# A change to a kernel

A Trainium2 kernel in Tile. Each change is traced through the code before it is run; then its result is given, and at the end why.

## The inputs

From the reference program:

~~~python
D_MODEL = 1024
BATCH = 1
SEQ = 256
DEPTH = 1
DEC_BATCH = 1
DEC_SEQ = 1024
PAST_LEN = 128
N_META = 16
GRID_W = 64
HEAD_DIM = 64
ATTN_WIDTH = D_MODEL // 2
N_Q_HEADS = ATTN_WIDTH // HEAD_DIM
N_KV_HEADS = N_Q_HEADS // 4
Q_PER_KV = N_Q_HEADS // N_KV_HEADS
KV_WIDTH = N_KV_HEADS * HEAD_DIM
FOURIER_WIDTH = D_MODEL // 2
N_FOURIER_GROUPS = 4
FOURIER_GROUP = FOURIER_WIDTH // N_FOURIER_GROUPS
D_FF = -(-(8 * D_MODEL) // (3 * 256)) * 256
IN_WIDTH = ATTN_WIDTH + 2 * KV_WIDTH + FOURIER_WIDTH + 2 * D_MODEL
ROPE_AXIS_DIM = HEAD_DIM // 2
ROPE_THETA = 10000.0
Q_BLOCK = 128
EPS = 1e-6
kernel_name = "hybrid_fnet_gqa_axial_rope_encoder"
_drawn_inputs = setup_inputs
def setup_inputs(seed: int = 0) -> dict:
    key = jax.random.key(seed)
    ks = jax.random.split(key, 14)
    def w(k, shape, fan_in, extra=1.0):
        return jax.random.normal(k, shape, jnp.float32) * (fan_in ** -0.5) * extra
    def gain(k, shape):
        return 1.0 + 0.02 * jax.random.normal(k, shape, jnp.float32)
    return {
        "x_prompt": jax.random.normal(ks[0], (BATCH, SEQ, D_MODEL), jnp.float32),
        "x_sample": jax.random.normal(ks[1], (DEC_BATCH, DEC_SEQ, D_MODEL), jnp.float32),
        "meta_tokens": jax.random.normal(ks[2], (N_META, D_MODEL), jnp.float32),
        "norm_mix_g": gain(ks[3], (DEPTH, D_MODEL)),
        "w_in": w(ks[4], (DEPTH, D_MODEL, IN_WIDTH), D_MODEL),
        "q_norm_g": gain(ks[5], (DEPTH, HEAD_DIM)),
        "k_norm_g": gain(ks[6], (DEPTH, HEAD_DIM)),
        "w_attn_o": w(ks[7], (DEPTH, ATTN_WIDTH, D_MODEL), ATTN_WIDTH),
        "w_four_o": w(ks[8], (DEPTH, FOURIER_WIDTH, D_MODEL), FOURIER_WIDTH),
        "w_out": w(ks[9], (DEPTH, D_MODEL, D_MODEL), D_MODEL),
        "norm_ffn_g": gain(ks[10], (DEPTH, D_MODEL)),
        "w_ffn_in": w(ks[11], (DEPTH, D_MODEL, 2 * D_FF), D_MODEL),
        "w_ffn_out": w(ks[12], (DEPTH, D_FF, D_MODEL), D_FF),
        "final_norm_g": gain(ks[13], (D_MODEL,)),
    }
def setup_inputs(seed=0):
    import zlib
    import numpy as np
    out = dict(_drawn_inputs(seed))
    spreads = {}
    factors = {'norm_mix_g': 6.827,
     'q_norm_g': 8.0,
     'k_norm_g': 8.0,
     'norm_ffn_g': 4.168,
     'final_norm_g': 2.739}
    for name, (base, spread) in spreads.items():
        noise = np.random.default_rng([zlib.crc32(name.encode()), seed]).standard_normal(out[name].shape)
        drawn = base * np.exp(spread * noise) if base else spread * noise
        out[name] = __import__('jax').numpy.asarray(drawn.astype(out[name].dtype))
    for name, factor in factors.items():
        out[name] = (out[name] * factor).astype(out[name].dtype)
    return out
~~~

## The kernel

This version passes the check below. Parts that the changes do not touch are left out, as marked.

~~~python
from collections import deque
import numpy as np
import concourse.bacc as bacc
import concourse.bass as bass
import concourse.tile as tile
from concourse import mybir
F32 = mybir.dt.float32
F32R = mybir.dt.float32r
AF = mybir.ActivationFunctionType
ALU = mybir.AluOpType
AX = mybir.AxisListType
PSUM = bass.MemoryType.PSUM
# ... lines 13 to 16 left out
N_META = 16
# ... lines 18 to 20 left out
NKV = 2
# ... lines 22 to 25 left out
SEQ_P = 256
LS = SEQ_S + N_META
LP = SEQ_P + N_META
SCALE = HD ** -0.5
CH_N = (512, 512, 256)
# ... lines 31 to 41 left out
QSTART = 22
KVSTART = 60
# ... lines 44 to 55 left out
class Slots:
# ... lines 57 to 64 left out
    def get(self, name, dtype=F32, where=""):
        best = []
        if self.free:
            best.append((self.free[0][0] + (1 << 30) * (where == "t"), 2, None))
        if where != "s":
            for i, (dt, _, parts) in self.open.items():
                if dt == dtype and parts:
                    best.append((parts[0][0], 0, i))
            if self.free3:
                best.append((self.free3[0][0] + (1 << 29), 1, None))
        _, kind, i = min(best, key=lambda b: b[:2])
        if kind == 2:
            i = self.free.popleft()[1]
            return Slot(("s", i), self.tile(f"slot{i}", 1, dtype, name))
        if kind == 1:
            when, i = self.free3.popleft()
            self.open[i] = dtype, self.tile(f"three{i}", 3, dtype, name), deque((when, j) for j in range(3))
        _, t, parts = self.open[i]
        j = parts.popleft()[1]
        return Slot(("p", i, j), t[:, j * SLOT : (j + 1) * SLOT])
# ... lines 85 to 87 left out
    def put(self, *slots):
        for s in slots:
            self.clock += 1
            kind, i = s.i[:2]
            if kind == "s":
                self.free.append((self.clock, i))
            elif kind == "t":
                self.free3.append((self.clock, i))
            else:
                parts = self.open[i][2]
                parts.append((self.clock, s.i[2]))
                if len(parts) == 3:
                    del self.open[i]
                    self.free3.append((self.clock, i))
# ... lines 102 to 108 left out
def f32(ap):
    return ap.bitcast(F32)
def run_all(gen):
    for _ in gen:
        pass
def weave(main, side, share):
    debt, live = 0.0, True
    for cost in main:
        debt += cost * share
        while live and debt > 0:
            try:
                debt -= next(side)
            except StopIteration:
                live = False
    return live
class Filler:
    def __init__(self, gen):
        self.gen, self.debt, self.live = gen, 0.0, True
    def __call__(self, cost):
        self.debt += cost
        while self.live and self.debt > 0:
            try:
                self.debt -= next(self.gen)
            except StopIteration:
                self.live = False
    def rest(self):
        if self.live:
            run_all(self.gen)
def chain(*gens):
    for g in gens:
        yield from g
class Kernel:
    def __init__(self, tc, nc, a, o, pools):
        self.tc, self.nc, self.a, self.o = tc, nc, a, o
        self.const, self.small, self.dram, big = pools
        self.later = None
        self.sl = Slots(big, N_SLOTS, N_TRIPLES)
# ... lines 146 to 151 left out
        self.gates = [
            [self.dram.tile([P, n], F32, name=f"gate{u}_{i}") for i, n in enumerate(CH_N)]
# ... lines 154 to 158 left out
        self.a_d = [[self.dram.tile([512, n], F32, name=f"a_d{i}{x}") for x in range(2)] for i, n in enumerate(CH_N)]
        self.f_d = self.dram.tile([516, NL], F32, name="f_d")
        self.fo_d = [self.dram.tile([P, 1280], F32, name=f"fo_d{i}") for i in range(8)]
    def split(self, src, n, name, lo_engine=None, where=""):
        nc = self.nc
        hi, lo = self.sl.get(name + "h", F32R, where), self.sl.get(name + "l", F32R, where)
        nc.scalar.copy(hi[:, :n], src[:, :n])
        (lo_engine or nc.gpsimd).tensor_tensor(lo[:, :n], src[:, :n], f32(hi[:, :n]), op=ALU.subtract)
        return hi, lo
    def load_split(self, srcs, n, name, lo_engine=None, where=""):
        raw = self.sl.get(name, F32, where)
        self.nc.sync.dma_start(raw[:, :n], srcs)
        hi, lo = self.split(raw, n, name, lo_engine, where)
        self.sl.put(raw)
        return hi, lo
    def three(self, out, pairs, first=True, last=True):
        mm = self.nc.tensor.matmul
        n = len(pairs)
        for i, ((sh, slo), (mh, ml)) in enumerate(pairs):
            mm(out, sh, mh, start=first and i == 0, stop=False)
            mm(out, sh, ml, start=False, stop=False)
            mm(out, slo, mh, start=False, stop=last and i == n - 1)
    def rstd(self, ss, n, scale, eps, name):
# ... lines 182 to 184 left out
        nc.gpsimd.tensor_scalar(r[:p, 0, :n], ss, scale, eps, op0=ALU.mult, op1=ALU.add)
        nc.gpsimd.tensor_tensor(r[:p, 1, :n], r[:p, 0, :n], self.mhalf[:p, :n], op=ALU.pow)
        return r[:, 1, :]
    def norm(self, x, out, g, rows=P, name=""):
# ... lines 189 to 192 left out
        if g is None:
            nc.vector.tensor_scalar(out[:rows, :D], x[:rows, :D], r[:rows, 0:1], None, op0=ALU.mult)
            return
        nc.vector.scalar_tensor_tensor(
            out[:rows, :D], x[:rows, :D], r[:rows, 0:1], g[:rows, :D], op0=ALU.mult, op1=ALU.mult
# ... lines 198 to 212 left out
    def free_hT(self, t):
        self.sl.put(*t["hi"], *t["lo"])
# ... lines 215 to 219 left out
    def transpose_pair(self, hs, t, off, ps, name, tag="tr"):
# ... lines 221 to 231 left out
    def gained(self, t, ks, lo, hi, pt):
        n = hi - lo
        for part in range(2):
            for j, k in enumerate(ks):
# ... lines 236 to 239 left out
                else:
                    self.nc.vector.scalar_tensor_tensor(l, src, g, f32(h), op0=ALU.mult, op1=ALU.subtract)
    def stage_a(self, ps):
        nc, a, sl = self.nc, self.a, self.sl
        order = [(0, 0), (0, 256), (2, 0), (1, 0), (1, 256)]
        loaded = {}
        def load(i):
            if i >= len(order):
                return
            c, off = order[i]
            src = a["x_prompt"] if c == 2 else a["x_sample"]
            base = off if c == 2 else c * 512 + off
            xs = []
            for j in range(2):
                x = sl.get("x")
                nc.sync.dma_start(x[:, :D], src[base + j * P : base + (j + 1) * P, :])
                xs.append(x)
            loaded[i] = xs
        wf = []
        def load_w():
            if len(wf) < 4:
                wf.append(self.load_split(a["w_f"][len(wf)], D, "wf", nc.vector))
        E = mybir.EngineType
        self.hT = [None, None, None]
        self.fT = [sl.get(f"fT{g}") for g in range(4)]
        self.fTp = [sl.get(f"fTp{g}") for g in range(2)]
        def tiles(i):
            c, off = order[i]
            if self.hT[c] is None:
                self.hT[c] = self.new_hT(c, "hT", 272)
            hs = []
            for x in loaded.pop(i):
# ... lines 272 to 274 left out
                hs.append(h)
            run_all(self.transpose_pair(hs, self.hT[c], off, ps, f"x{i}"))
            sl.put(*hs)
        def meta():
            self.norm(xm, hm, None, N_META, "m")
            pt = ps.tile([P, 512], F32, tag="tr", name="mtr")
            for k in range(KD):
                nc.tensor.transpose(
                    pt[:, k * N_META : (k + 1) * N_META], hm[:N_META, k * P : (k + 1) * P], self.ident[:N_META, :N_META]
                )
            self.gained(self.hT[2], range(KD), 256, 272, pt)
            sl.put(xm, hm)
        def fgemm(c, lo, hi):
            n = hi - lo
            for g in range(4):
                wh, wl = wf[g]
                pf = ps.tile([P, 512], F32, tag="mm", name=f"f{c}_{g}")
                self.three(
                    pf[:, :n],
                    [
                        ((wh[:, k * P : (k + 1) * P], wl[:, k * P : (k + 1) * P]), self.hpair(self.hT[c], k, lo, hi))
# ... lines 296 to 298 left out
                if c < 2:
                    b = N_META + 512 * c + lo
                    nc.scalar.copy(self.fT[g][:, b : b + n], pf[:, :n])
                else:
                    b = (g % 2) * 272
                    fp = self.fTp[g // 2]
                    nc.scalar.copy(fp[:, b + N_META : b + 272], pf[:, :256])
                    nc.vector.tensor_copy(fp[:, b : b + N_META], pf[:, 256:272])
                    nc.vector.tensor_copy(self.fT[g][:, :N_META], pf[:, 256:272])
        load(0)
# ... lines 309 to 314 left out
        with self.tc.manual_schedule(engines={E.PE, E.Activation, E.DVE, E.Pool}):
            x0, x1 = loaded.pop(0)
# ... lines 317 to 319 left out
            nc.vector.scalar_tensor_tensor(
                h1[:, :D], x1[:, :D], 1.0, x1[:, :D], op0=ALU.mult, op1=ALU.mult, accum_out=ss[:, 1:2]
            )
            pg = ps.tile([P, 512], F32, tag="mm", name="gain")
            nc.tensor.transpose(pg[:, :KD], rows[:KD, :P], self.ident[:KD, :KD])
            nc.vector.tensor_copy(self.gcol[:], pg[:, :KD])
            for x, h, i in ((x0, h0, 0), (x1, h1, 1)):
                r = self.rstd(ss[:, i : i + 1], 1, 1.0 / D, EPS, f"x0{i}")
                nc.vector.tensor_scalar(h[:, :D], x[:, :D], r[:, 0:1], None, op0=ALU.mult)
            wf.append(self.split(raw, D, "wf"))
            sl.put(raw, x0, x1, rows)
            self.hT[0] = self.new_hT(0, "hT")
            run_all(self.transpose_pair([h0, h1], self.hT[0], 0, ps, "x0"))
            sl.put(h0, h1)
        load_w()
        load(1)
# ... lines 336 to 338 left out
        load(2)
        xm, hm = sl.get("xm"), sl.get("hm")
        nc.sync.dma_start(xm[:N_META, :D], a["meta_tokens"])
        fgemm(0, 0, 256)
        tiles(2)
        meta()
        load(3)
        fgemm(0, 256, 512)
        tiles(3)
        load(4)
        fgemm(2, 0, 272)
        tiles(4)
        fgemm(1, 0, 512)
# ... lines 352 to 360 stand in the diff
                raws[i] = sl.get("wg")
                nc.sync.dma_start(raws[i][:, :D], a["w_g"][order[i]])
        def need(i, half):
            if i >= len(order):
                return
            if half == 0:
                units[i] = sl.get("wgh", F32R), sl.get("wgl", F32R)
            hi, lo = units[i]
            s = slice(half * 512, (half + 1) * 512)
            nc.scalar.copy(hi[:, s], raws[i][:, s])
            lo_engine.tensor_tensor(lo[:, s], raws[i][:, s], f32(hi[:, s]), op=ALU.subtract)
            if half:
# ... lines 373 to 379 stand in the diff
                work()
            else:
                self.later.append(work)
        load(0)
        need(0, 0)
        need(0, 1)
        load(1)
# ... lines 387 to 394 stand in the diff
                for k in range(KD):
                    s = slice(k * P, (k + 1) * P)
                    self.three(
                        pg[:, :n], [((wh[:, s], wl[:, s]), self.hpair(self.hT[c], k, 0, n))], k == 0, k == KD - 1
                    )
                    if c == chunks[0] and k == 1:
                        do(lambda i=i: need(i + 1, 0))
                    if c == chunks[0] and k == 4:
                        do(lambda i=i: (need(i + 1, 1), load(i + 2)))
                    if k == KD - 1:
                        do(lambda u=u, c=c, n=n, pg=pg: out(u, c, n, pg))
                    yield 3 * n / 2.4
            sl.put(wh, wl)
    def fourier(self, ps):
        nc, a, sl = self.nc, self.a, self.sl
        E = [sl.get(f"fe{j}") for j in range(2)]
        O = [sl.get(f"fo{j}") for j in range(2)]
        Ep, Op = sl.get("fep"), sl.get("fop")
        def fold(src, b, L, e, eb, o, ob, eng):
            h = L // 2
            eng.tensor_tensor(
                e[:, eb + 1 : eb + h], src[:, b + 1 : b + h], src[:, b + L - 1 : b + h : -1], op=ALU.add
            )
            eng.tensor_tensor(
                o[:, ob + 1 : ob + h], src[:, b + 1 : b + h], src[:, b + L - 1 : b + h : -1], op=ALU.subtract
# ... lines 420 to 423 left out
        for g in range(4):
            b = (g % 2) * 521
            fold(self.fT[g], 0, LS, E[g // 2], b, O[g // 2], b, nc.vector)
            fold(self.fTp[g // 2], (g % 2) * 272, LP, Ep, g * 137, Op, g * 137, nc.vector)
# ... lines 428 to 431 left out
        def chan(seq):
# ... lines 433 to 436 left out
            for j in range(nt):
# ... lines 438 to 452 left out
                for base, w, src in ((0, 64, ev[:, :, :64]), (256, 1, ev[:, :, 64:65])):
                    hv = u.v(4, w, b + base)[:m]
                    lv = u.v(4, w, b + 260 + base)[:m]
                    nc.scalar.copy(hv, src)
                    nc.vector.tensor_tensor(lv, src, f32(hv), op=ALU.subtract)
                b = (j % 2) * 512
                u = uo[j // 2]
                nc.scalar.copy(u[:m, b : b + 256], po[:m, :256])
                nc.vector.tensor_tensor(u[:m, b + 256 : b + 512], po[:m, :256], f32(u[:m, b : b + 256]), op=ALU.subtract)
# ... lines 462 to 479 left out
        def u_of(kind, p, uu, j, m):
            if kind == "e":
                return u_e(uu, j, m, p, 0), u_e(uu, j, m, p, 1)
            if kind == "o":
                return u_o(uu, j, m, p, 0), u_o(uu, j, m, p, 1)
            return u_4(uu, j, m, 0), u_4(uu, j, m, 1)
        def store(kind, p, st, lo, n):
            row = {"e": p * P, "o": 256 + p * P, "4": 512}[kind]
            m = 4 if kind == "4" else P
            nc.sync.dma_start(self.f_d[row : row + m, lo : lo + n], st[:m, :n])
        ms = [P, 9]
        for kind, p in kinds:
            rows = 4 if kind == "4" else P
            pf = ps.tile([P, 512], F32, tag="mm", name=f"fp{kind}{p}")
            tb = 2 * NLP if kind == "o" else 0
            self.three(
                pf[:rows, :NLP],
                [
                    (u_of(kind, p, up, j, m), (tp[j][:m, tb : tb + NLP], tp[j][:m, tb + NLP : tb + 2 * NLP]))
# ... lines 499 to 501 left out
            st = self.small.tile([P, 512], F32, tag="stage", name=f"fps{kind}{p}")
            nc.vector.tensor_copy(st[:rows, :NLP], pf[:rows, :NLP])
            store(kind, p, st, NLS, NLP)
# ... lines 505 to 513 left out
        for i, (kind, p) in enumerate(kinds):
            if i == 1:
                tab("s")
            rows = 4 if kind == "4" else P
            tt = tabs["s" if kind == "o" else "c"]
            st = sl.get("fst")
            for half in range(2):
                pf = ps.tile([P, 512], F32, tag="mm", name=f"fs{kind}{p}{half}")
                b = half * 260
                self.three(
                    pf[:rows, :260],
                    [
                        (u_of(kind, p, us, j, m), (tt[j][:m, b : b + 260], tt[j][:m, 520 + b : 520 + b + 260]))
# ... lines 527 to 548 left out
        nc, sl = self.nc, self.sl
# ... lines 550 to 581 left out
    def kv_pass(self, ps):
        nc, a, sl = self.nc, self.a, self.sl
# ... lines 584 to 636 left out
    def q_pass(self, ps):
        nc, a, sl = self.nc, self.a, self.sl
# ... lines 639 to 642 left out
        for c, off, rows, t in self.TILES[:10]:
# ... lines 644 to 654 left out
            def post(t=t, qs=qs):
                qT = sl.get("qT")
                for half in range(2):
                    pt = ps.tile([P, 512], F32, tag="tr", name=f"qtr{t}{half}")
                    for i in range(4):
                        b = (half * 4 + i) * P
                        nc.tensor.transpose(pt[:, i * P : (i + 1) * P], f32(qs[:, b : b + P]), self.ident[:])
                    (nc.scalar.copy if half else nc.vector.tensor_copy)(qT[:, half * 512 : (half + 1) * 512], pt[:])
# ... lines 663 to 672 left out
    def attention(self, ps, tiles, tag_s, tag_v):
        nc, sl = self.nc, self.sl
        units = [(t, g) for t in tiles for g in range(NKV)]
# ... lines 676 to 682 left out
        class Second:
            def __init__(me, t, g, ps4, slots):
# ... lines 685 to 687 left out
                me.keys.append((self.V[10], N_META, n * P))
# ... lines 689 to 691 left out
            def turn(me):
# ... lines 693 to 697 left out
                nc.scalar.copy(pT[:rows, :512], pt[:rows, :])
                nc.vector.tensor_tensor(pT[:rows, 512:1024], pt[:rows, :], f32(pT[:rows, :512]), op=ALU.subtract)
                if len(late) == 2:
                    product()
                late.append((me, me.j, pT))
# ... lines 703 to 706 left out
        def product():
# ... lines 708 to 719 left out
            nc.scalar.copy(aos[:, :512], me.pv[:])
# ... lines 721 to 729 left out
        def turns(k):
            for me, ready in list(queue):
# ... lines 732 to 738 left out
        for i, (t, g) in enumerate(units):
            if g == 0:
                load_q(tiles.index(t) + 1)
            if t < 8:
                seq, L, cuts = "s", LS, (0, 264, 776, LS)
            else:
                seq, L, cuts = "p", LP, (0, LP)
            per = SLOT // L
            ps4, slots = [], []
            for h in range(4):
                hq = q[t][:, (4 * g + h) * P : (4 * g + h + 1) * P]
                if S is None or t < 8:
                    S = ps.tile([P, 1536], F32, tag=tag_s, name=f"S{t}{g}{h}")
                base = 248 if t < 8 else (4 * i + h) % 3 * 512
                for lo, hi in zip(cuts, cuts[1:]):
# ... lines 754 to 759 left out
                nc.vector.tensor_reduce(nb, S[:, base : base + L], axis=AX.X, op=ALU.max, negate=True)
# ... lines 761 to 763 left out
                if h % per == 0:
                    slots.append(sl.get("p"))
                p = slots[-1][:, (h % per) * L : (h % per + 1) * L]
                self.last_exp = nc.scalar.activation(p, S[:, base : base + L], AF.Exp, bias=nb, accum_out=total)
                yield "end" if i + 1 == len(units) else seq, 0, False
                def scale(p=p, rc=rc, total=total):
                    nc.vector.reciprocal(rc, total)
                    nc.vector.tensor_scalar(p, p, rc, None, op0=ALU.mult)
                ps4.append(p)
                turns(1)
                yield "end" if i + 1 == len(units) else seq, 0 if queue else 1000, True
                n += 1
            if g == NKV - 1:
                sl.put(q.pop(t))
                if t == tiles[-1]:
                    sl.put(*self.kv_slots[:6])
            queue.append((Second(t, g, ps4, slots), n + 1))
        scale()
        while queue:
            for half in range(2):
                turns(half)
                yield "drain", 0, True
            n += 1
        while late:
            product()
# ... lines 789 to 795 stand in the diff
            else:
                self.later.append(work)
        def load(i):
            if i < 8:
# ... lines 800 to 805 stand in the diff
            w = raws.pop(i)
            vec = nc.vector.tensor_tensor
            vec(w[:, :256], w[:, :256], w[:, 512:768], op=ALU.add)
            vec(w[:, 256:512], w[:, 768:1024], w[:, 256:512], op=ALU.subtract)
            u = units[i] = sl.get("wmf2", F32R)
            nc.scalar.copy(u[:, :512], w[:, :512])
            vec(u[:, 512:1024], w[:, :512], f32(u[:, :512]), op=ALU.subtract)
            sl.put(w)
        raw = [sl.get("fr") for _ in range(4)]
        for k, r in enumerate(raw):
            nc.sync.dma_start(r[:, :NL], self.f_d[k * P : (k + 1) * P, :])
        tails = [(sl.get("x64r"), sl.get("x64", F32R), self.f_d[512:516, :], NL, 32)]
        tails.append((sl.get("y64r"), sl.get("y64", F32R), a["w_64"], D, 64))
# ... lines 819 to 822 left out
        load(0)
        yield 0
        fh, fl = [], []
        def part(r):
            h, l = sl.get("fh", F32R), sl.get("fl", F32R)
            nc.scalar.copy(h[:, :NL], r[:, :NL])
            nc.gpsimd.tensor_tensor(l[:, :NL], r[:, :NL], f32(h[:, :NL]), op=ALU.subtract)
            sl.put(r)
            fh.append(h)
            fl.append(l)
        def tail(r, t, n, lo):
            for b in (0, 32, 64):
                nc.scalar.copy(t[b : b + 4, :n], r[b : b + 4, :n])
            x = slice(lo, lo + 4)
# ... lines 837 to 842 stand in the diff
        x64, y64 = tails[0][1], tails[1][1]
        for r in raw:
            do(lambda r=r: part(r))
        yield 1500
        for i in range(8):
            for half in range(2):
                c = slice(half * HL, (half + 1) * HL)
                pp = []
                for odd in range(2):
                    pm = self.mm[0].tile([P, 512], F32, tag=self.mm[1], name=f"fo{i}{half}{odd}")
                    if odd == 0:
                        nc.tensor.matmul(
                            pm[:, :HL], y64[:68, i * P : (i + 1) * P], x64[:68, c], start=True, stop=False
                        )
                    for k in range(2 * odd, 2 * odd + 2):
                        u = units[i]
                        w = u[:, k * P : (k + 1) * P], u[:, 512 + k * P : 512 + (k + 1) * P]
                        self.three(
                            pm[:, :HL], [(w, (fh[k][:, c], fl[k][:, c]))], odd == 1 and k == 2, k % 2 == 1
                        )
# ... lines 863 to 869 stand in the diff
                    nc.scalar.copy(st[:, 512 : 512 + HL], pp[1][:, :HL])
                    spans = [(1, HL, LS, 0, 0)]
                    if half:
                        spans = [(1 + HL, NLS - HL, LS, 0, 0), (1, NLP, LP, NLS - HL, SEQ_S)]
# ... lines 874 to 888 stand in the diff
        do(lambda: sl.put(*fh, *fl, x64, y64))
    def load_af(self, c):
        nc, sl = self.nc, self.sl
        n = CH_N[c]
        per = 1024 // n
        out = self.af[c] = []
        pieces = [(self.a_d[c], j) for j in range(4 // per)]
        loaded = {}
        def load(i):
            if i == len(pieces):
                return
            srcs, j = pieces[i]
            loaded[i] = [sl.get("af") for _ in srcs]
            for src, raw in zip(srcs, loaded[i]):
                nc.sync.dma_start(
                    raw.v(per, n), src[:][j * per * P : (j + 1) * per * P, :].rearrange("(k p) n -> p k n", p=P)
                )
        load(0)
        yield 1
        for i in range(len(pieces)):
            load(i + 1)
            raws = loaded.pop(i)
            if len(raws) == 2:
                r, x = (r[:, :1024] for r in raws)
                nc.vector.tensor_tensor(r, r, x, op=ALU.add)
            out.append(self.split(raws[0], 1024, "af", nc.vector, "t"))
            sl.put(*raws)
            yield 1
# ... lines 917 to 983 stand in the diff
                if i % per == 0:
                    where = "s" if c else "t"
                    mh.append(sl.get(f"mh{c}", F32R, where))
                    ml.append(sl.get(f"ml{c}", F32R, where))
                pm = self.mm[0].tile([P, 512], F32, tag=self.mm[1], name=f"m{c}{i}")
                for k in range(4):
                    w = hl[:, k * P : (k + 1) * P], hl[:, 512 + k * P : 512 + (k + 1) * P]
                    mv = tuple(af[c][k // per][x][:, (k % per) * n : (k % per + 1) * n] for x in range(2))
# ... lines 992 to 1003 stand in the diff
    def w_out(self, tiles, ps, then=None, apart=False):
        nc, a, sl = self.nc, self.a, self.sl
        units = {}
        def need(i):
            if i < 8 and i not in units:
                engine = nc.vector if i in DVELO else nc.gpsimd
                units[i] = self.load_split(a["w_out"][i], 1024, "wo", engine, "s")
        def left(t, k):
            c = t // 4
            n = CH_N[c]
# ... lines 1014 to 1023 left out
        def add(t, half, acc):
            X = self.X[t][:, half * 512 : (half + 1) * 512]
            nc.vector.tensor_tensor(X, X, acc[:], op=ALU.add)
            if half:
                nc.sync.dma_start(self.x_d[t][:], self.X[t][:, :D])
        need(0)
        yield 0
        for half in range(2):
            acc = [
                ps[0].tile([P, 512], F32, tag="out" if i < 4 else "in", name=f"wo{t}{half}")
                for i, t in enumerate(tiles)
            ]
            if half and apart:
                need(7)
                next(then)
                for ti, t in enumerate(tiles):
                    for kk in range(4):
                        product(acc[ti], t, kk, units[4 + kk])
                        yield 1300
                    add(t, half, acc[ti])
                for kk in range(4):
                    sl.put(*units.pop(4 + kk))
                continue
            for kk in range(4):
                i = half * 4 + kk
                need(i + 1)
                if apart and kk >= 2:
                    need(i + 3)
# ... lines 1052 to 1057 left out
                if i == 7:
                    next(then)
                w = units.pop(i)
# ... lines 1061 to 1064 left out
            for ti, t in enumerate(tiles):
                add(t, half, acc[ti])
# ... lines 1067 to 1079 left out
    def h2_norm(self, tiles, gf):
        for t in tiles:
            if t not in self.h2:
                h = self.h2[t] = self.sl.get("h2", F32, "s")
                self.norm(self.X[t], h, gf, P, f"n2{t}")
                self.sl.put(self.X.pop(t))
    def second_norm(self, u, v, chunk, off, gf, ps):
        nc, sl = self.nc, self.sl
        self.h2_norm((u, v), gf)
        hs = [self.h2.pop(t) for t in (u, v)]
        yield LAG
        def turn(i, half):
            pt = ps.tile([P, 512], F32, tag="in", name=f"h2{u}{i}{half}")
            for k in range(4):
                kk = 4 * half + k
                nc.tensor.transpose(pt[:, k * P : (k + 1) * P], hs[i][:, kk * P : (kk + 1) * P], self.ident[:])
            return pt[:]
        def put(op, src):
            if (chunk, op) not in self.left:
                self.left_op(chunk, op)
            h, l, n, bh, bl = self.left[chunk, op]
            hv, lv = (x.v(4, n, b)[:, :, off : off + P] for x, b in ((h, bh), (l, bl)))
            sv = src.rearrange("p (k c) -> p k c", k=4)
            nc.scalar.copy(hv, sv)
            nc.vector.tensor_tensor(lv, sv, f32(hv), op=ALU.subtract)
# ... lines 1105 to 1112 left out
        nc.scalar.copy(a21, p21)
        s1 = add(hs[1][:, :512], a21, p22, ALU.subtract)
        put(1, s1)
        yield 2000
        s2 = add(hs[0][:, :512], s1, p11, ALU.subtract)
        put(3, s2)
        yield 1000
        put(4, add(a21, p11, a21, ALU.subtract))
# ... lines 1121 to 1127 left out
    def ffn_units(self):
        nc, a, sl = self.nc, self.a, self.sl
        raws = {}
        def load(e, x):
            if e < len(STEPS):
                raw = raws[e, x] = sl.get("wi", F32, "s")
                nc.sync.dma_start(raw[:, :1024], a["w_fi"][2 * STEPS[e][0] + x])
        def add(out, x, y):
            nc.vector.tensor_tensor(out, x, y, op=ALU.add)
        load(0, 0)
# ... lines 1138 to 1163 left out
    def ffn_in(self, ps, units, side, then):
        nc, sl = self.nc, self.sl
        s0, s1, s2 = (sl.get(f"sc{i}", F32, "s") for i in range(3))
        scratch = [(s1[:, 0:384], s1[:, 384:768], s0[:, 0:768], s2[:, 0:768])]
        ahead = deque()
        def need(n):
            while len(ahead) < n:
                w = next(units, None)
                if w is None:
                    return
                ahead.append(w)
        vec = nc.vector.tensor_tensor
        p5, gate = {}, {}
        for e, (f, chunks) in enumerate(STEPS):
# ... lines 1178 to 1239 left out
    def ffn_out(self, ps):
        nc, a, sl = self.nc, self.a, self.sl
# ... lines 1242 to 1244 left out
        order = [(j, k) for j in range(7) for k in ks]
        raws, left, right, w, loaded, late = {}, {}, {}, {}, set(), deque()
        def load(i):
            if i >= len(order) or i in loaded:
                return
            loaded.add(i)
            j, k = order[i]
            raws[i] = sl.get("act")
            nc.sync.dma_start(raws[i][:, :640], self.act_d[j][k][:])
            if j < 2:
                w[k, j] = sl.get("wfo")
                nc.sync.dma_start(w[k, j][:, :D], a["w_fo"][k + j * NH])
        def add(out, x, y):
            vec(out, x, y, op=ALU.add)
        def need(i):
            if i >= len(order) or i in left:
                return
            j, k = order[i]
            b11, b12 = w[k, 0][:, :512], w[k, 0][:, 512:1024]
            if j > 1:
                b21, b22 = w[k, 1][:, :512], w[k, 1][:, 512:1024]
            if j == 1:
                add(b11, b11, b12)
            if j == 3:
                add(b11, b11, b22)
            if j == 4:
                add(b12, b12, b22)
            src = (b11, b11, b21 if j > 1 else None, b11, b12, b22 if j > 1 else None, b21 if j > 1 else None)[j]
            raw = raws.pop(i)
            left[i] = [sl.get("act2", F32R) for _ in range(2)]
            for x, (lo, n) in zip(left[i], ((0, 384), (384, 256))):
                nc.scalar.copy(x[:, :n], raw[:, lo : lo + n])
                vec(x[:, n : 2 * n], raw[:, lo : lo + n], f32(x[:, :n]), op=ALU.subtract)
            sl.put(raw)
            r = right[i] = sl.get("wfo2", F32R)
            nc.scalar.copy(r[:, :512], src)
            vec(r[:, 512:1024], src, f32(r[:, :512]), op=ALU.subtract)
            if j == 4:
                add(b21, b21, b11)
                sl.put(w[k, 0])
            if j == 6:
                sl.put(w[k, 1])
# ... lines 1287 to 1294 left out
        def product(acc, i, t, lo=0, hi=512):
            r = right[i]
            self.three(
                acc[:, : hi - lo],
                [(cols(i, t), (r[:, lo:hi], r[:, 512 + lo : 512 + hi]))],
                order[i][1] == ks[0],
                order[i][1] == ks[-1],
            )
        X = {}
        def load_x(half):
            for t in halves[half]:
# ... lines 1306 to 1311 left out
        for i in range(3):
            load(i)
        for i in range(2):
            need(i)
        yield
        u2, t5 = parts(), parts()
        for j in range(7):
            acc = {}
            for kk in range(NH):
                i = j * NH + kk
                lead = LEAD[j]
                for x in range(lead + 2):
                    load(i + x)
                for x in range(lead + 1):
                    need(i + x)
# ... lines 1327 to 1336 left out
                if j < 6:
                    sl.put(*left.pop(i), right.pop(i))
# ... lines 1339 to 1356 left out
    def ffn_sum(self, j, t, acc, X, halves, u2, t5, gl, late):
        vec = self.nc.vector.tensor_tensor
        x1, x2 = (X.get(h[t]) for h in halves)
        if j == 0:
            self.nc.scalar.copy(u2[t], acc[:])
        elif j == 1:
            self.nc.scalar.copy(t5[t], acc[:])
# ... lines 1364 to 1367 left out
        elif j == 3:
            vec(u2[t], u2[t], acc[:], op=ALU.add)
            vec(t5[t], t5[t], u2[t], op=ALU.subtract)
        elif j == 4:
            v = x2[:, 512:1024]
            vec(v, v, acc[:], op=ALU.subtract)
            vec(v, v, t5[t], op=ALU.add)
            vec(u2[t], u2[t], acc[:], op=ALU.add)
        elif j == 5:
# ... lines 1377 to 1379 left out
            late.append((halves[0][t], x1))
# ... lines 1381 to 1388 left out
    def finish_part(self, t, X, y, p, gl):
# ... lines 1390 to 1395 left out
        def gain(lo, hi):
            nc.vector.tensor_tensor(X[:, lo:hi], X[:, lo:hi], gl[:, lo:hi], op=ALU.mult)
        if i:
            gain(*THIRDS[i - 1])
        if i == 2:
# ... lines 1401 to 1403 left out
            nc.vector.tensor_scalar(y[:, :512], X[:, :512], r[:, 0:1], None, op0=ALU.mult)
# ... lines 1405 to 1408 left out
        y = self.sl.get("y")
        self.norm(X, y, gl, P, f"fin{t}")
        self.store(t, y, 0, D, self.nc.sync)
        self.sl.put(y, X)
    def psum(self, name, tags):
        return PsumPools(self.tc, name, tags)
    def build(self):
        sl = self.sl
        with self.psum("pa", {"tr": 3, "mm": 4}) as ps:
# ... lines 1418 to 1437 stand in the diff
        units = self.ffn_units()
        w1 = self.w_out((4, 6, 5, 7), ps_e, units, True)
        w02 = self.w_out((0, 2, 1, 3, 8, 9), ps_e, w1)
        m12 = self.merge([1, 2], w02)
        m0 = self.merge([0], m12)
        with self.psum("pd", {"S": (1, 1536), "tr": 2, "pv": 1, "g": 2}) as ps:
            E = mybir.EngineType
            self.mm = ps, "g"
            with self.tc.manual_schedule(engines={E.PE, E.Activation, E.DVE}):
                later = self.later = deque()
                for kind, more, slack in self.attention(ps, [8, 9] + list(range(8)), "S", "pv"):
                    while slack and later:
                        later.popleft()()
                    gates(self.FILL[kind] + more)
                while later:
                    later.popleft()()
                self.later = None
            af = self.load_af(0)
            next(af)
            gates(1300)
            next(m0)
# ... lines 1459 to 1466 stand in the diff
            run_all(m0)
            run_all(m12)
            gf = self.load_gain("norm_ffn_g")
            run_all(w02)
            self.left, self.h2 = {}, {}
            pairs = [self.second_norm(u, v, i >= 3, i % 3 * P, gf, ps) for i, (u, v) in enumerate(PAIRS)]
            early = chain(*pairs[:3])
            with self.tc.manual_schedule(engines={E.PE}):
                weave(w1, early, 1.0)
                run_all(early)
# ... lines 1477 to 1479 left out
            self.ffn_in(ps, units, chain(*pairs[3:]), out)
            run_all(out)
# ... lines 1482 to 1499 left out
def tables():
# ... lines 1501 to 1505 left out
    def pos(L, nt, ls):
        n = np.arange(nt * P)[:, None]
        ang = 2 * np.pi * ((n * ls[None]) % L) / L
        keep = (n <= L // 2) * (L ** -0.5)
        return np.cos(ang) * keep, np.sin(ang) * keep
    for s, x in zip("cs", pos(LS, 5, np.arange(1, 521))):
        t["pos_" + s] = np.concatenate(parts(x), axis=1).reshape(5, P, 1040)
    cp, sp = pos(LP, 2, np.arange(1, NLP + 1))
# ... lines 1514 to 1522 left out
    t["rope_m"] = rope(np.full(N_META, -1), np.arange(N_META))
    return {k: np.ascontiguousarray(v, dtype=np.float32) for k, v in t.items()}
def layout(x_prompt, x_sample, meta_tokens, norm_mix_g, w_in, q_norm_g, k_norm_g, w_attn_o, w_four_o, w_out,
# ... lines 1526 to 1528 left out
    def units(m):
# ... lines 1530 to 1546 left out
    ug, uu = units(wfi[:, :D_FF]), units(wfi[:, D_FF:])
    d = {
# ... lines 1549 to 1555 left out
        "w_f": units(w[:, 768:1280]),
        "w_g": units(w[:, 1280:]),
        "w_q": rows(w[:, :512], 2),
        "w_kv": rows(w[:, 512:768], 4),
        "w_ma": units(A(w_attn_o)[0]),
        "w_mf": units(fa),
        "w_64": w4[:, 64],
        "w_mb": units(fb),
# ... lines 1564 to 1568 left out
def kernel(**inputs):
# ... lines 1570 to 1573 left out
    a = {k: nc.dram_tensor(k, v.shape, F32, kind="ExternalInput").ap() for k, v in arrays.items()}
    o = {
        "y_prompt": nc.dram_tensor("y_prompt", (SEQ_P, D), F32, kind="ExternalOutput").ap(),
        "y_sample": nc.dram_tensor("y_sample", (SEQ_S, D), F32, kind="ExternalOutput").ap(),
    }
    with tile.TileContext(nc) as tc:
        with (
            tc.tile_pool(name="const", bufs=1) as const,
            tc.tile_pool(name="small", bufs=2) as small,
            tc.tile_pool(name="dram", bufs=1, space=DRAM) as dram,
            tc.tile_pool(name="big", bufs=1) as big,
# ... lines 1585 to 1589 left out
~~~

## The check

Each version is built for the chip and then run in the instruction-level simulator with its race detector on. The run must end, and the outputs must be finite and agree with the reference within bounds. A version can fail by a data race, a semaphore race, a deadlock, NaN or inf, wrong values, a read of memory that it has not written, or a refusal by the build. The simulator fills memory that was never written with NaN and refuses most reads of bytes that still belong to an earlier tile. Tile gives a tile its slot at its first write; tiles of one tag take their slots in the order in which the code first writes them, while other ready work may be reordered; a deadlock over slots is found when the kernel is built.

## Change 1, to the kernel above

~~~diff
--- before.py
+++ after.py
@@ -352,9 +352,8 @@
         for h, l in wf:
             sl.put(h, l)
     FILL = {"s": 640, "p": 400, "end": 640, "drain": 900}
-    def gate_gen(self, chunks, lo_engine, then=None):
+    def gate_gen(self, order, chunks, lo_engine):
         nc, a, sl = self.nc, self.a, self.sl
-        order = list(range(16))
         raws, units = {}, {}
         def load(i):
             if i < len(order):
@@ -373,7 +372,10 @@
                 sl.put(raws.pop(i))
         def out(u, c, n, pg):
             st = self.small.tile([P, 512], F32, tag="stage", name=f"gs{u}_{c}")
-            nc.scalar.copy(st[:, :n], pg[:, :n])
+            if u < 8:
+                nc.scalar.copy(st[:, :n], pg[:, :n])
+            else:
+                nc.scalar.activation(st[:, :n], pg[:, :n], AF.Sigmoid)
             nc.scalar.dma_start(self.gates[u][c][:], st[:, :n])
         def do(work):
             if self.later is None:
@@ -387,8 +389,6 @@
         yield 0
         for i, u in enumerate(order):
             wh, wl = units.pop(i)
-            if then and i == 14:
-                next(then)
             for c in chunks:
                 n = CH_N[c]
                 pg = self.mm[0].tile([P, 512], F32, tag=self.mm[1], name=f"g{u}_{c}")
@@ -789,7 +789,9 @@
         sl.put(*self.kv_slots[6:])
     def fourier_out(self):
         nc, a, sl = self.nc, self.a, self.sl
-        raws, units = {}, {}
+        self.free_hT(self.hT[1])
+        self.free_hT(self.hT[2])
+        raws, units, gates = {}, {}, {}
         def do(work):
             if self.later is None:
                 work()
@@ -800,6 +802,12 @@
                 raws[i] = sl.get("wmf")
                 nc.sync.dma_start(raws[i][:, :512], a["w_mf"][i])
                 nc.sync.dma_start(raws[i][:, 512:1024], a["w_mb"][i])
+        def load_gates(i):
+            if i < 8:
+                gates[i] = sl.get("fg"), sl.get("fgp")
+                for c in range(3):
+                    b, n = 512 * (c % 2), CH_N[c]
+                    nc.sync.dma_start(gates[i][c // 2][:, b : b + n], self.gates[8 + i][c][:])
         def need(i):
             if i >= 8:
                 return
@@ -837,6 +845,7 @@
             nc.gpsimd.tensor_tensor(t[x, :n], r[x, :n], f32(t[x, :n]), op=ALU.subtract)
             sl.put(r)
         load(1)
+        load_gates(0)
         do(lambda: need(0))
         for r, t, _, n, lo in tails:
             do(lambda r=r, t=t, n=n, lo=lo: tail(r, t, n, lo))
@@ -863,7 +872,7 @@
                         yield 3 * HL / 2.2
                     pp.append(pm)
                 if half == 0:
-                    do(lambda i=i: (need(i + 1), load(i + 2)))
+                    do(lambda i=i: (need(i + 1), load(i + 2), load_gates(i + 1)))
                 def out(i=i, half=half, pp=pp):
                     st, sd = sl.get("fst"), sl.get("fsd")
                     nc.scalar.copy(st[:, :HL], pp[0][:, :HL])
@@ -874,15 +883,23 @@
                     for l, n, L, b, t0 in spans:
                         skip = max(0, N_META - l)
                         x, y = st[:, b : b + n], st[:, 512 + b : 512 + b + n]
-                        nc.gpsimd.tensor_tensor(sd[:, b + skip : b + n], x[:, skip:], y[:, skip:], op=ALU.add)
-                        t = t0 + l + skip - N_META
-                        nc.sync.dma_start(self.fo_d[i][:, t : t + n - skip], sd[:, b + skip : b + n])
+                        d = sd[:, b + skip : b + n]
+                        nc.gpsimd.tensor_tensor(d, x[:, skip:], y[:, skip:], op=ALU.add)
+                        g = gates[i][L == LP]
+                        t = l + skip - N_META
+                        nc.gpsimd.tensor_tensor(d, d, g[:, t : t + n - skip], op=ALU.mult)
+                        t += t0
+                        nc.sync.dma_start(self.fo_d[i][:, t : t + n - skip], d)
                         n -= l + n - 1 == L // 2
                         d = sd[:, 512 + b : 512 + b + n]
                         nc.gpsimd.tensor_tensor(d, x[:, n - 1 :: -1], y[:, n - 1 :: -1], op=ALU.subtract)
-                        t = t0 + L - (l + n - 1) - N_META
+                        t = L - (l + n - 1) - N_META
+                        nc.gpsimd.tensor_tensor(d, d, g[:, t : t + n], op=ALU.mult)
+                        t += t0
                         nc.sync.dma_start(self.fo_d[i][:, t : t + n], d)
                     sl.put(st, sd)
+                    if half:
+                        sl.put(*gates.pop(i))
                 do(out)
                 yield 0
             do(lambda i=i: sl.put(units.pop(i)))
@@ -917,67 +934,57 @@
     def merge(self, chunks, then):
         nc, a, sl = self.nc, self.a, self.sl
         raws, units = {}, {}
+        first = 0 in chunks
         def load(i):
             if i == 8:
                 return
-            wa = sl.get("wm")
-            nc.sync.dma_start(wa[:, :512], a["w_ma"][i])
+            wa = None
+            if first:
+                wa = sl.get("wm")
+                nc.sync.dma_start(wa[:, :512], a["w_ma"][i])
             gts = []
             for c in chunks:
                 n = CH_N[c]
-                gt, fo = sl.get("gt"), sl.get("fo")
+                gt = sl.get("gt")
                 nc.sync.dma_start(gt[:, :n], self.gates[i][c][:])
-                nc.sync.dma_start(gt[:, n : 2 * n], self.gates[8 + i][c][:])
-                gts.append((gt, fo))
+                nc.sync.dma_start(gt[:, n : 2 * n], self.fo_d[i][:, 512 * c : 512 * c + n])
+                gts.append(gt)
             raws[i] = wa, gts
-        def load_fo(i):
-            if i == 8:
-                return
-            for c, (gt, fo) in zip(chunks, units[i][1] if i in units else raws[i][1]):
-                n = CH_N[c]
-                nc.sync.dma_start(fo[:, :n], self.fo_d[i][:, 512 * c : 512 * c + n])
-        def gate_fo(i):
-            if i == 8:
-                return
-            for c, (gt, fo) in zip(chunks, units[i][1]):
-                n = CH_N[c]
-                nc.gpsimd.tensor_tensor(fo[:, :n], fo[:, :n], gt[:, n : 2 * n], op=ALU.mult)
         def need(i):
             if i == 8:
                 return
-            wa, gts = raws.pop(i)
-            hl = sl.get("wm2", F32R, "t")
-            nc.scalar.copy(hl[:, :512], wa[:, :512])
-            nc.vector.tensor_tensor(hl[:, 512:1024], wa[:, :512], f32(hl[:, :512]), op=ALU.subtract)
-            for c, (gt, fo) in zip(chunks, gts):
+            wa, units[i] = raws.pop(i)
+            if first:
+                hl = sl.get("wm2", F32R, "t")
+                nc.scalar.copy(hl[:, :512], wa[:, :512])
+                nc.vector.tensor_tensor(hl[:, 512:1024], wa[:, :512], f32(hl[:, :512]), op=ALU.subtract)
+                sl.put(wa)
+                self.wm.append(hl)
+            for c, gt in zip(chunks, units[i]):
                 n = CH_N[c]
                 with self.tc.issue_after(self.last_exp.ins):
-                    nc.scalar.activation(gt[:, : 2 * n], gt[:, : 2 * n], AF.Sigmoid)
-            sl.put(wa)
-            units[i] = hl, gts
+                    nc.scalar.activation(gt[:, :n], gt[:, :n], AF.Sigmoid)
+        if first:
+            self.wm = []
         load(0)
         need(0)
         af = self.af
-        if 0 not in chunks:
+        if not first:
             for c in chunks:
-                run_all(self.load_af(c))
+                if c not in af:
+                    run_all(self.load_af(c))
         for c in chunks:
             self.M[c] = [], []
         load(1)
         yield 0
-        load_fo(0)
-        load_fo(1)
-        gate_fo(0)
         for i in range(8):
             need(i + 1)
-            gate_fo(i + 1)
             if i < 6:
                 load(i + 2)
-                load_fo(i + 2)
-            hl, gts = units.pop(i)
+            hl, gts = self.wm[i], units.pop(i)
             if i == 7:
                 next(then)
-            for c, (gt, fo) in zip(chunks, gts):
+            for c, gt in zip(chunks, gts):
                 n = CH_N[c]
                 mh, ml = self.M[c]
                 per = 1024 // n
@@ -992,12 +999,13 @@
                     self.three(pm[:, :n], [(w, mv)], k == 0, k == 3)
                     yield 3 * n / 2.4
                 nc.vector.tensor_tensor(gt[:, :n], pm[:, :n], gt[:, :n], op=ALU.mult)
-                nc.vector.tensor_tensor(gt[:, :n], gt[:, :n], fo[:, :n], op=ALU.add)
+                nc.vector.tensor_tensor(gt[:, :n], gt[:, :n], gt[:, n : 2 * n], op=ALU.add)
                 b = (i % per) * n
                 nc.scalar.copy(mh[-1][:, b : b + n], gt[:, :n])
                 nc.vector.tensor_tensor(ml[-1][:, b : b + n], gt[:, :n], f32(mh[-1][:, b : b + n]), op=ALU.subtract)
-                sl.put(gt, fo)
-            sl.put(hl)
+                sl.put(gt)
+            if not first:
+                sl.put(hl)
         for c in chunks:
             for h, l in af[c]:
                 sl.put(h, l)
@@ -1418,20 +1426,20 @@
             self.stage_a(ps)
         with self.psum("pb", {"mm": 4, "tr": 2, "g": 2}) as ps:
             self.mm = ps, "g"
-            gates = self.gate_gen([0], self.nc.vector)
+            four = self.gate_gen(range(8, 16), [0, 1, 2], self.nc.vector)
+            gates = chain(self.gate_gen(range(8), [0], self.nc.vector), four)
             q_pass, kv_pass = self.q_pass(ps), self.kv_pass(ps)
             def ahead(main, start, then):
                 for i, cost in enumerate(main):
                     if i == start:
                         next(then)
                     yield cost
-            weave(ahead(self.fourier(ps), QSTART, q_pass), gates, 0.6)
-            weave(ahead(q_pass, KVSTART, kv_pass), gates, 0.62)
-            weave(kv_pass, gates, 0.6)
+            weave(ahead(self.fourier(ps), QSTART, q_pass), gates, 1.1)
+            weave(ahead(q_pass, KVSTART, kv_pass), gates, 1.1)
+            weave(kv_pass, gates, 1.1)
             run_all(gates)
             self.free_hT(self.hT[0])
-            fo = self.fourier_out()
-            gates = Filler(chain(self.gate_gen([1, 2], self.nc.gpsimd, fo), fo))
+            gates = Filler(chain(self.gate_gen(range(8), [1, 2], self.nc.gpsimd), self.fourier_out()))
             next(gates.gen)
         self.M, self.X, self.af = {}, {}, {}
         ps_e = []
@@ -1459,8 +1467,6 @@
             for _ in af:
                 gates(1300)
             gates.rest()
-            self.free_hT(self.hT[1])
-            self.free_hT(self.hT[2])
         with self.psum("pe", {"in": 4, "out": 4}) as ps:
             self.mm = ps, "in"
             ps_e.append(ps)
~~~

### Trace

1. Hunks in order.
- `gate_gen` takes `order`; units 8 to 15 store a `Sigmoid` into `self.gates[u]`; the `then` hook goes.
- `fourier_out` frees `hT[1]` and `hT[2]` at its start, loads gates into slots `fg`/`fgp`, and multiplies on gpsimd before writing `fo_d`.
- `merge` keeps the split weights in `self.wm` for both passes, loads `fo_d` in `load`, and drops the `fo` slots.
- `build`: units 8 to 15 for all chunks run under PSUM pool `pb`. The attention filler becomes 8 units of chunks [1, 2], then `fourier_out`. The late `free_hT` lines go.

2. Gate data. `out` writes `self.gates[u][c][:]` for u 8..15 and c 0, 1, 2. `run_all(gates)` exhausts the chain before the new `Filler` is built, and `self.later` is None there, so no store is deferred. `load_gates(i)` fills `gates[i][0]` at 0..511 and 512..1023 (c 0, 1), and `gates[i][1]` at 0..255 (c 2). Every byte read has a writer traced earlier.

3. Indices in `out` of `fourier_out`, with L=1040 and HL=328 (half of 656).
- Half 0: l=1, skip=15, t=0, 313 columns. The mirror has n=328 and t=1040-328-16=696, reaching 1024.
- Half 1: l=329, t=313, 192 columns to 505. The mirror has n=191 and t=505, reaching 696.
- Prompt: t=0, 121 columns. The mirror has n=135 and t=121, ending at 256.
The gate index omits `t0`, and `t += t0` follows for DRAM. These agree. The gpsimd operands are all SBUF slots, so the PSUM prohibition is not touched.

4. `merge` weights. m0 sets `self.wm = []`, and `need(0)` through `need(7)` append eight. At i=7 `next(then)` starts m12, whose loop reads `self.wm[i]` and puts it back. Indices are sound. Whether the slots suffice depends on `N_SLOTS`, which is left out; `fo` slots are saved meanwhile.

5. Does `load(0)` in `next(m0)` read `fo_d[0]` before `gates.rest()`? Filler costs: the gate part is 8 units x 8 x (640 + 320) = 61440. `fourier_out` adds 1500 and 8 x 2 x 4 x (3·328/2.2 = 447.3) = about 28625. Total is about 91565. The attention budget is 16 prompt heads x 2 x 400 = 12800, plus 64 sample heads x 2 x 640 = 81920, so 94720 before extras. The filler therefore ends inside attention, and `while later:` drains the queue. The read of `fo_d` follows its writers, so this closes.

6. The same count shows something else: `fourier_out` begins at about 61440 of budget, in the middle of the sample heads, with `self.later` a live deque. Earlier its 16-unit gate part alone cost 16 x 7680 = 122880, above the printed fill budget. The deferral of `out` inside attention must be run by hand.

7. PSUM tag there: `self.mm = ps, "g"` with `"g": 2`. Each half makes two `pm` tiles. Half n writes pm0 into one slot and pm1 into the other, so both are held. Their only readers are in `out`: `nc.scalar.copy(st[:, :HL], pp[0][:, :HL])` and the copy of `pp[1]`. `do(out)` only appends this to `later`.

8. Does the generator stop there? Next is `yield 0`. In `Filler.__call__`, `while self.live and self.debt > 0: self.debt -= next(self.gen)` subtracts 0, so the debt stays positive and the generator resumes in the same call. It goes into half n+1 and traces a matmul into a new `pm`. That third tile of tag `g` has its first write before `out(n)` has been traced, and it needs the slot of pm0(n), which is free only after `out(n)`'s ACT copy.

9. When is `out(n)` emitted? In `build`, `while slack and later` pops before `gates(...)`, and only on a yield whose third item is True. Suppose half n ends during the `gates` call after a True yield. The next head of attention then traces its S matmuls on PE, the `tensor_reduce`, and `nc.scalar.activation(p, S[...], AF.Exp, ...)`; it yields False with no pop. Only the following True yield emits the copy.

10. Orders under `manual_schedule(engines={E.PE, E.Activation, E.DVE})`.
- PE: matmul of half n+1, then S matmuls of head h+1.
- ACT: Exp of head h+1, then the copy of `pp[0]`.
The half n+1 matmul waits for the copy to release the slot. The copy is behind Exp on ACT. Exp waits for S, and S is behind the half n+1 matmul on PE. That is a cycle. The Trainium skill states that ScalarE is strict FIFO and that matmuls start in program order, so neither queue can go round it.

11. Could half n always end in the other window, after a False yield? Then `turns(1)` lies between, whose `turn` puts a PE transpose and `nc.scalar.copy(pT[:rows, :512], pt[:rows, :])` ahead of the pop, which can close the same loop when a turn is due. Sixteen halves cost about 1789 each against 1280 per head, so the phase drifts and both windows are met. Lines 754 to 763 are left out; a True yield between S and Exp would be needed to break the first case, and the printed lines show none.

12. Does the gate phase share this? Its chunk uses one `pg`, and with two slots the third `pg` first writes after a whole chunk of 2560 or 5120, beyond the 1280 window (longer with `queue` empty: 1800 in prompt heads, 2280 at most). The copy has been popped by then. That part is safe.

13. Lookahead in `fourier_out`: `need(i+1)` is queued about 1789 before its use, against a 1280 window, and the parts have 1500. These hold where `more` is 0. With `queue` empty, 1000 more would overrun; that depends on left-out lines of `turns`.

14. Weighing: data, indices and lifetimes agree. The fault met first should be a slot cycle on tag `g` between PE and ACT once `fourier_out` runs inside attention, found at build as a deadlock. The remaining doubt is the left-out lines and how manual order treats the wait.

Verdict before the run: it deadlocks (chance of passing: 36 in 100).

### Result

The version deadlocked.

~~~text
DeadlockException: Deadlock detected!
Tile wmf_772_5599 (needed by I-5600, InstDMACopy from kernel.py::803) is waiting for a slot of tag 'slot18' of pool 'big' (bufs=1); all of that tag's slots are held by wmf_743_5434.
Tile fo010_5580 (needed by I-5581, InstMatmult from kernel.py::863) is waiting for a slot of tag 'g' of pool 'pd' (bufs=2); all of that tag's slots are held by fo000_5511, fo001_5541.
If the tiles on a line above must be live at the same time, raise bufs= for their tag or give some of them another tag.
  line 1585, in kernel: with tile.TileContext(nc) as tc:
~~~

## Trying a fix

Steps 7 to 10 found it: `fo000_5511` and `fo001_5541` are pp of half 0, `fo010_5580` is the third `g` tile, and `out` still waits in `later`. `wmf_772_5599` is stuck as a consequence. Emitting `out` directly supplies the readers before the next matmul is traced.

~~~diff
--- before.py
+++ after.py
@@ -901,5 +901,5 @@
                     if half:
                         sl.put(*gates.pop(i))
-                do(out)
+                out()
                 yield 0
             do(lambda i=i: sl.put(units.pop(i)))
~~~

Both PSUM copies of a half now stand in the ACT order before any matmul of the next half, so each `g` slot is released by earlier code. No yield cost changes, so `need` and `load_gates` keep their places. The new risk is slot choice: `out` takes two slots at other moments, possibly before `turns(1)` returns some, and left-out pool sizes decide that. Values in the later merge are a smaller doubt. Chance of passing: 77 in 100.

The patched version passed the check.

The pass confirms that the deferral of `out` was the fault, and that the left-out pool sizes admit its slots at the new moments. It does not show that `wmf_772_5599` was stuck "as a consequence"; that is likely. The patched version was not run on a chip. The patch cures the fault for the check. It gives up placing these two copies at the slack points of attention. Emptying `later` inside `Filler.__call__`, between the `next` that appended `out` and the one that writes the new tile, would also trace the copies in time; it was not tried. Emptying it only before the call would not do, since both happen in one call.

## Why change 1 failed

Deciding rule, from the code and the message: with two buffers and an order fixed by `manual_schedule`, a tag's third tile must not be traced ahead of its holder's last reader when that reader's in-order queue also waits for work behind the new tile's write.

Before change 1, the 16-unit gate part alone cost more than the printed budget of attention, so these halves likely ran after `self.later = None`, undeferred.

On a chip. The build stops while the instructions are being ordered, so no program exists and nothing reaches a chip.

The trace in hindsight. The forecast was right. Steps 7 to 10 decided it: two held slots, `yield 0` resuming in the same call, and the late copy. The message shows the block at the very first pair of halves.

The recounted sums agree: 61440, about 91565, 94720, 122880, and about 1789 against 1280.

The second waiting tile was not foreseen. Step 11 rested on lines 754 to 763, step 13 on whether `queue` is empty, which left-out lines of `turns` decide, and step 4 on `N_SLOTS`. The deadlock settles step 11 in outcome only; which window was met is not shown. The patched version keeps every yield cost and the deferral of `part` and `need`, so the doubt in step 13 did not come true in this run. Its pass also answers step 4 for that version.

To carry over. When a change moves generator work into a phase where its PSUM copies are deferred to a queue, check whether the generator can write a tile beyond the tag's `bufs` before the queue is emptied, and whether the copy's engine, in its fixed order, must first wait for work that stands behind that write. If both hold, empty the queue earlier or emit those copies undeferred. A `yield 0` does not pause a consumer that loops while its debt is positive.
